# A change to a kernel

A Trainium2 kernel in raw Bass. Each change is traced through the code before it is run; then its result is given, and at the end why.

## The inputs

From the reference program:

~~~python
D_MODEL = 2048
BATCH = 1
SEQ = 256
DEPTH = 2
CHUNK = 64
N_MIXERS = 2
N_A = (DEPTH + 1) // 2
N_B = DEPTH // 2
RMS_EPS = 1e-6
A_HEAD = 64
A_HEADS = D_MODEL // A_HEAD
A_DECAY_LORA = max(32, int(round(1.8 * D_MODEL ** 0.5 / 32)) * 32)
A_AAA_LORA = max(32, int(round(1.8 * D_MODEL ** 0.5 / 32)) * 32)
A_MV_LORA = max(32, int(round(1.3 * D_MODEL ** 0.5 / 32)) * 32)
A_GATE_LORA = max(32, int(round(0.6 * D_MODEL ** 0.8 / 32)) * 32)
A_GN_EPS = A_HEAD * 1e-5
B_HEADS = 16
B_HEAD_DIM = 128
B_KV_RANK = 512
B_IDX_HEADS = 8
B_IDX_DIM = 128
TOPK_MAX = 256
Q_BLOCK = 128
B_Q_W = B_HEADS * B_HEAD_DIM
B_QI_W = B_IDX_HEADS * B_IDX_DIM
B_IN_W = B_Q_W + B_KV_RANK + B_QI_W + B_IDX_DIM + B_IDX_HEADS
B_SCALE = B_HEAD_DIM ** -0.5
B_IDX_W_SCALE = (B_IDX_HEADS ** -0.5) * (B_IDX_DIM ** -0.5)
D_FF = ((8 * D_MODEL // 3 + 255) // 256) * 256
kernel_name = 'hybrid_rwkv7_dsa_adaln_encoder'
~~~

The reference program's inputs, by name, type and shape:

~~~text
x: float32 [1, 256, 2048]
c: float32 [1, 2048]
ada_w: float32 [2, 2048, 12288]
ada_b: float32 [2, 12288]
a_mu: float32 [1, 6, 2048]
a_w_rkv: float32 [1, 3, 2048, 2048]
a_w0: float32 [1, 2048]
a_w1: float32 [1, 2048, 96]
a_w2: float32 [1, 96, 2048]
a_a0: float32 [1, 2048]
a_a1: float32 [1, 2048, 96]
a_a2: float32 [1, 96, 2048]
a_v0: float32 [0, 2048]
a_v1: float32 [0, 2048, 64]
a_v2: float32 [0, 64, 2048]
a_g1: float32 [1, 2048, 256]
a_g2: float32 [1, 256, 2048]
a_k_k: float32 [1, 2048]
a_k_a: float32 [1, 2048]
a_r_k: float32 [1, 32, 64]
a_ln_w: float32 [1, 2048]
a_ln_b: float32 [1, 2048]
a_w_o: float32 [1, 2048, 2048]
b_w_in: float32 [1, 2048, 3720]
b_kv_norm: float32 [1, 512]
b_kidx_norm: float32 [1, 128]
b_w_uk: float32 [1, 16, 128, 512]
b_w_uv: float32 [1, 16, 512, 128]
b_w_o: float32 [1, 2048, 2048]
f_w1: float32 [2, 2048, 5632]
f_w3: float32 [2, 2048, 5632]
f_w2: float32 [2, 5632, 2048]
final_norm: float32 [2048]
~~~

## The kernel

This version passes the check below. Parts that the changes do not touch are left out, as marked.

~~~python
from contextlib import ExitStack
import concourse.bass as bass
from concourse import mybir
P = 128
T = 256
D = 2048
KT = D // P
FF = 5632
FT = FF // P
HD = 64
C = 64
NC = T // C
COLS = 256
UK = 4
UNIT = UK * COLS
RAW, SPL = 8, 4
# ... lines 17 to 45 left out
class Evac:
# ... lines 47 to 57 left out
    def small_out(self, act, i, g, used):
# ... lines 59 to 61 left out
        p.nc.scalar.activation(self.small[:, g], p.ps[:, 2 * g:2 * g + 2, T:2 * T], ACT.Copy).then_inc(p.s(f"small_out{g}"), 1)
# ... lines 63 to 87 left out
        at = 16 * self.scale + k
# ... lines 89 to 93 left out
        at = 16 * self.shift + k
# ... lines 95 to 98 left out
        at = 16 * self.shift + k
        p.nc.vector.scalar_tensor_tensor(p.act_lo[:, k, :], p.nt[:, k % 4, :], p.mod[:, at:at + 1],
                                         p.act_hi[:, k, :].bitcast(F32), ADD, SUB).then_inc(p.s("act_ready"), 1)
class Mixed:
# ... lines 103 to 113 left out
    def m1(self, act, k, c):
# ... lines 115 to 117 left out
        p.nc.scalar.activation(p.m1[:, c % 2:c % 2 + 1, :], p.hpad[:, bass.ds(k, 1), 1:T + 1], ACT.Copy,
# ... lines 119 to 124 left out
    def copy(self, act, k, c):
        p = self.p
        act.wait_ge(p.s("mixed"), k + (self.m0 + 1))
        p.nc.scalar.activation(self.hi[:, bass.ds(k, 1), :], p.mixf[:, c:c + 1, :], ACT.Copy).then_inc(p.s("act_hi"), 1)
# ... lines 129 to 136 left out
    def low(self, dve, k, c=None):
        p = self.p
        c = k % 4 if c is None else c
# ... lines 140 to 156 left out
class MixedWhole:
# ... lines 158 to 160 left out
    def act_one(self, act, mu, k, step, c):
        p = self.p
        act.wait_ge(p.s("mixed"), step + (self.m0 - 1))
        p.nc.scalar.activation(p.m1[:, c % 2:c % 2 + 1, :], p.hpad[:, bass.ds(k, 1), 1:T + 1], ACT.Copy,
# ... lines 165 to 182 left out
class ToScratch(Evac):
# ... lines 184 to 192 left out
    def pool(self, pool):
        p = self.p
        with pool.Fori(0, self.n) as i:
# ... lines 196 to 199 left out
class AddGated(Evac):
# ... lines 201 to 230 left out
    def scaled(self, act, m):
        p = self.p
        p.nc.scalar.activation(p.fin[:, bass.ds(m, 1), :], p.x[:, bass.ds(m, 1), :], ACT.Copy,
# ... lines 234 to 251 left out
    def last_act(self, act):
# ... lines 253 to 259 left out
        act.sem_inc(p.s("small_out1"), 1)
        act.sem_inc(p.s("group_taken1"), 1)
# ... lines 262 to 273 left out
class Glu(Evac):
# ... lines 275 to 278 left out
    def act(self, act, i, g, used):
# ... lines 280 to 285 left out
        else:
            act.wait_ge(s("hidden"), i + (self.c + 2))
            nc.scalar.activation(p.hid_hi[:, bass.ds(i * 2, 2), :], p.hf[:], ACT.Copy).then_inc(s("hid_hi"), 1)
# ... lines 289 to 307 left out
class ToProj(Evac):
# ... lines 309 to 314 left out
    def dve_end(self, dve):
# ... lines 316 to 319 left out
        dve.sem_inc(p.s("proj_done"), 1)
# ... lines 321 to 328 left out
class Linear:
# ... lines 330 to 342 left out
        self.stretches, at = [], 0
# ... lines 344 to 351 left out
    def over(self, eng, lo, hi, body):
        if hi - lo == 1:
            body(lo)
        elif hi > lo:
            with eng.Fori(lo, hi) as i:
# ... lines 357 to 361 left out
    def sync(self, sp):
# ... lines 363 to 365 left out
        def raw_pair(i, source, a, r):
            for u in range(RAW):
                if source is not None:
                    sp.wait_ge(s("unit_split"), i * 8 + (self.s0 + u + 1))
                    p.load_unit(sp, u, source(i, u))
                if a is not None and u % 4 == 1:
# ... lines 372 to 425 left out
        at = 1 if self.order or s0 == 0 else 0
# ... lines 427 to 437 left out
    def vector(self, dve):
# ... lines 439 to 457 left out
        for lo, hi, a in self.stretches:
            def body(i, tail=False):
                for u in range(4, 7):
                    p.split_lo(dve, i, u, s0, size)
                if a is not None:
# ... lines 463 to 465 left out
                if tail and evac.by_tile:
                    if a is not None:
# ... lines 468 to 476 left out
                for u in range(4):
                    if a is not None and u == 3:
# ... lines 479 to 486 left out
            def ordered():
# ... lines 488 to 490 left out
                if a is not None:
# ... lines 492 to 499 left out
                if a is not None:
# ... lines 501 to 512 left out
            if a is not None and (a + 2 * (hi - lo)) % 16 == 0:
# ... lines 514 to 547 left out
        at = 0
# ... lines 549 to 561 left out
class Loras:
# ... lines 563 to 610 left out
    def take(self, act, n):
# ... lines 612 to 615 left out
        if q == 2:
            nc.scalar.activation(self.out(q, t), o, ACT.Copy).then_inc(s("lora_taken"), 1)
# ... lines 618 to 622 left out
    def scalar(self, act):
# ... lines 624 to 631 left out
        nc.scalar.activation(p.lhid[0:96, 1, :], ps[0:96, 5, 0:T], ACT.Copy).then_inc(s("lora_taken"), 1)
# ... lines 633 to 645 left out
        at = slice(ADA_LORA, ADA_FIRST)
# ... lines 647 to 684 left out
    def tensor(self, pe):
        p, nc, s, ps = self.p, self.p.nc, self.p.s, self.p.ps
        for n, units, kt, cols, banks, done in self.inner:
# ... lines 688 to 702 left out
            pe.sem_inc(s("lora_in"), 1)
# ... lines 704 to 707 left out
class Entry:
# ... lines 709 to 813 left out
    def m1(self, act, q, k):
# ... lines 815 to 817 left out
        at = 16 * self.inputs[q][0] + k
        p.nc.scalar.activation(p.m1[:, n % 2, :], p.hpad[:, k, 1:T + 1], ACT.Copy, scale=p.omu[:, at:at + 1]).then_inc(p.s("mix_m1"), 1)
# ... lines 820 to 824 left out
        to = p.mixf[:, k % 4, :] if q else self.inputs[0][1][:, k, :]
        at = PV_MU + 16 * self.inputs[q][0] + k
        p.nc.vector.scalar_tensor_tensor(to, p.hpad[:, k, 0:T], p.pv[:, at:at + 1], p.m1[:, n % 2, :], MUL,
                                         ADD).then_inc(p.s("mixed"), 1)
    def high(self, act, k):
        p = self.p
        act.wait_ge(p.s("mixed"), self.nth(1, k) + 1)
        p.nc.scalar.activation(self.inputs[1][1][:, k, 0, :], p.mixf[:, k % 4, :], ACT.Copy).then_inc(p.s("act_hi"), 1)
# ... lines 833 to 843 left out
    def scalar(self, act):
# ... lines 845 to 866 left out
        nc.scalar.activation(p.ada_ring[:, 0, 0:2 * 512], p.ps[:, 0:2, :].rearrange("p b t -> p (b t)"), ACT.Copy).then_inc(s("group_taken0"), 1)
        act.sem_inc(s("small_out0"), 1)
        act.sem_inc(s("small_out1"), 1)
        act.wait_ge(s("first_used"), 2 * KT)
        nc.scalar.activation(p.ada_ring[:, 1, 0:2 * 512], p.ps[:, 4:6, :].rearrange("p b t -> p (b t)"), ACT.Copy).then_inc(s("rest_taken"), 1)
    def vector(self, dve):
# ... lines 873 to 920 left out
        dve.sem_inc(s("ada_loaded0"), 16 * KT)
        dve.sem_inc(s("ada_loaded1"), 16 * KT)
# ... lines 923 to 926 left out
    def tensor(self, pe):
# ... lines 928 to 947 left out
        with pe.Fori(1, KT // 4) as i:
# ... lines 949 to 951 left out
class Attention:
# ... lines 953 to 958 left out
    def __init__(self, prog, following):
# ... lines 960 to 965 left out
        self.taken = prog.cgs_of_proj
# ... lines 967 to 976 left out
    def pool(self, pool):
        pool.sem_inc(self.p.s("cleared"), 1)
# ... lines 979 to 982 left out
    def sync(self, sp):
# ... lines 984 to 988 left out
        def more(n):
# ... lines 990 to 996 left out
        for n in range(self.early):
            more(n)
        for k in range(HEADS):
# ... lines 1000 to 1002 left out
            for h, what in self.plan[k]:
                if what:
                    more(h)
# ... lines 1006 to 1013 left out
    def take_expanded(self, act, h):
        p, s = self.p, self.p.s
        act.wait_ge(s("vhp"), h + 1)
        p.nc.scalar.activation(p.kv[:, h].rearrange("p a t -> p (a t)"), p.ps[:, 1 + h % 2, :], ACT.Copy).then_inc(s("kv"), 1)
# ... lines 1018 to 1037 left out
    def scalar(self, act):
# ... lines 1039 to 1042 left out
        for g in range(2):
            act.wait_ge(s(f"group_taken{g}"), self.taken - 2)
# ... lines 1045 to 1050 left out
        nc.scalar.activation(p.small_beside_proj[:, 0], ps[:, 4:6, T:2 * T], ACT.Copy).then_inc(s("key_small"), 1)
# ... lines 1052 to 1069 left out
        for k in range(HEADS):
# ... lines 1071 to 1075 left out
            nc.scalar.activation(p.pT[k % 2][:], ps[:, 6 + k % 2, 0:3 * P], ACT.Copy).then_inc(s("pT"), 1)
# ... lines 1077 to 1085 left out
    def take_out(self, act, k):
        p, s = self.p, self.p.s
        act.wait_ge(s("outp"), k + 1)
        p.nc.scalar.activation(p.hid_hi[:, k:k + 1, :], p.ps[:, 3:4, 0:T], ACT.Copy).then_inc(s("o_hi"), 1)
# ... lines 1090 to 1118 left out
    def vector(self, dve):
# ... lines 1120 to 1149 left out
        for n in range(TOPK // 8):
            for qt in range(2):
                src = (p.wrk if n else p.sco)[:, qt, 0:width[qt]]
                if n:
                    dve.wait_ge(s("taken"), 2 * (n - 1) + qt + 1)
                nc.vector.max(p.top8[:, qt, :], src).then_inc(s("top8"), 1)
            for qt in range(2):
                src = (p.wrk if n else p.sco)[:, qt, 0:width[qt]]
                dve.wait_ge(s("top8"), 2 * n + qt + 1)
                nc.vector.match_replace(p.wrk[:, qt, 0:width[qt]], p.top8[:, qt, :], src, TAKEN).then_inc(s("taken"), 1)
        barr = (p.barr[:, 0:P], p.barr[:, P:P + T])
        for qt in range(2):
            dve.wait_ge(s("taken"), TOPK // 4 - 1 + qt)
# ... lines 1163 to 1228 left out
    def output_unit(self, pe, u):
        p, s = self.p, self.p.s
        if u == 0:
            pe.wait_ge(s("group_taken0"), self.taken)
# ... lines 1233 to 1311 left out
class Program:
# ... lines 1313 to 1333 left out
    def s(self, name):
        if name not in self.sems:
            self.sems[name] = self.nc.alloc_semaphore(name)
        return self.sems[name]
# ... lines 1338 to 1341 left out
    def arm(self, eng, names):
        for name in names:
            eng.sem_inc(self.s(name), 1)
    def layout(self):
        nc = self.nc
        at = [16512]
        def place(name, shape, dt=F32, offset=None):
# ... lines 1349 to 1351 left out
            if offset is None:
# ... lines 1353 to 1393 left out
        more = v("first_ring", [P, 2, D], o_split + 4 * SPL * UNIT)
        self.first_ring = [self.ada_ring[:, 0, :], self.ada_ring[:, 1, :], more[:, 0, :], more[:, 1, :]]
# ... lines 1396 to 1413 left out
        self.R = []
# ... lines 1415 to 1422 left out
        for j in range(2):
# ... lines 1424 to 1430 left out
            b["bon"] = [rw(f"bon{q}_{j}", [P, T]) for q in range(2)]
            for n in ("XE", "BF"):
# ... lines 1433 to 1441 left out
            for n in ("be", "ka", "vb", "g", "Ls", "Pn", "q1", "rk", "kk", "k2", "rb", "y", "yc", "yr", "yo"):
# ... lines 1443 to 1476 left out
    def load_first(self, sp, phase):
        if phase is None:
# ... lines 1479 to 1481 left out
    def split_hi(self, act, i, u, s0, p0, n):
# ... lines 1483 to 1486 left out
        self.nc.scalar.activation(self.whi[:, u % SPL, 0:n], self.raw[:, u, 0:n], ACT.Copy).then_inc(self.s("hi_ready"), 1)
# ... lines 1488 to 1537 left out
        at = slice(16 * piece, 16 * piece + 16)
# ... lines 1539 to 1582 left out
    def rwkv(self, loras):
        nc, s, ps, R = self.nc, self.mixing_sem, self.ps, self.R
# ... lines 1585 to 1602 left out
        L = KT // 2
        TILES = (2 * KT - (ADA_FIRST - ADA_LORA)) // L
# ... lines 1605 to 1609 left out
        def at(eng, i, name, j):
            wait(eng, name, i * 2 + (j + 1 + one(name)))
# ... lines 1612 to 1622 left out
        def sync(sp):
# ... lines 1624 to 1634 left out
            def tiles(i):
                for j in range(2):
                    for n in ("bon", "vb", "kka"):
# ... lines 1638 to 1644 left out
            def body(i, more):
                ada(i, 4, 5)
                ada(i + 1, 0, 1, 2)
                if more:
# ... lines 1649 to 1662 left out
            with sp.Fori(0, L - 2) as i:
                body(i, True)
            loras.sync_rest(sp, range(4))
            body(L - 2, False)
            loras.sync_rest(sp, range(4, 8))
            ada(L - 1, 4, 5)
            gates(L - 1)
        def scalar(act):
            def copy(name, dst, src, scale=1.0):
                nc.scalar.activation(dst, src, ACT.Copy, scale=scale).then_inc(s(name), 1)
            def col(i, first, j):
                return self.pv[:, bass.ds(i * 2 + (first + j), 1)]
            def prep_v(i):
                for j in range(2):
                    b = R[j]
                    act.wait_ge(s(f"in_loaded{j}"), i * 32 + 32)
                    past(act, i, "ka")
                    nc.scalar.activation(b["q1"][:], b["in"][:, 1, :], ACT.Copy, scale=col(i, PV_KK, j)).then_inc(s("q1"), 1)
            def prep_square(i):
                for j in range(2):
                    at(act, i, "q1", j)
                    nc.scalar.activation(R[j]["kk"][:], R[j]["q1"][:], ACT.Square).then_inc(s("sq"), 1)
            def prep_values(i):
                for j in range(2):
                    past(act, i, "VK")
                    copy("vb", R[j]["vb"][:], R[j]["in"][:, 2, :])
            def prep_exp(i):
                for j in range(2):
                    b = R[j]
                    at(act, i, "Ls", j)
                    past(act, i, "Pi_end")
                    nc.scalar.activation(b["Pi"][:, :, 1:], chunks(b["Ls"][:]), ACT.Exp, scale=DEC).then_inc(s("Pi"), 1)
                    nc.scalar.activation(b["Pn"][:], b["Ls"][:], ACT.Exp, scale=-DEC).then_inc(s("Pn"), 1)
            def prep_sums(i):
                for j in range(2):
                    at(act, i, "bon", j)
                    past(act, i, "kkn")
                    nc.scalar.activation(R[j]["rk"][:], bank(j, 0), ACT.Relu, bias=self.cst[:, 4:5]).then_inc(s("ssc"), 1)
            def prep_norm(i):
                for j in range(2):
                    at(act, i, "ssc", j)
                    nc.scalar.activation(R[j]["rk"][:], R[j]["rk"][:], ACT.Ln, scale=65536.0, bias=self.cst[:, 5:6]).then_inc(s("lnk"), 1)
                for j in range(2):
                    at(act, i, "lnk", j)
                    nc.scalar.activation(R[j]["rk"][:], R[j]["rk"][:], ACT.Exp, scale=-0.5, bias=self.cst[:, 2:3]).then_inc(s("rkn"), 1)
            def take_y(i):
                for j in range(2):
                    at(act, i, "Yp", j)
                    past(act, i, "yg")
                    b = R[j]
                    if j == 0:
                        nc.scalar.activation(b["yc"][:], bank(j, 0), ACT.Copy).then_inc(s("y0"), 1)
                    else:
                        nc.scalar.activation(b["yc"][H[1]], bank(j, 0)[H[0]], ACT.Copy)
# ... lines 1717 to 1727 stand in the diff
                    at(act, i, "lnv", j)
                    nc.scalar.activation(R[j]["yr"][:], R[j]["yr"][:], ACT.Exp, scale=-0.5).then_inc(s("rsv"), 1)
            def rounded(i):
                for j in range(2):
                    at(act, i, "yg", j)
                    nc.scalar.activation(self.hid_hi[:, bass.ds(i * 2 + j, 1), :], R[j]["yo"][:].unsqueeze(1), ACT.Copy).then_inc(s("y_hi"), 1)
            def keep(i):
                for j in range(2):
                    at(act, i, "al", j)
                    past(act, i, "Yp")
                    b = R[j]
                    if j == 0:
                        copy("kept", b["rho_al_kept"][:, 1:NC], b["rho_al"][:, 1:NC])
                    else:
                        nc.scalar.activation(b["rho_al_kept"][H[1], 1:NC], b["rho_al"][H[0], 1:NC], ACT.Copy)
                        copy("kept", b["rho_al_kept"][H[0], 1:NC], b["rho_al"][H[1], 1:NC])
            def evac(i, name, dst, b):
                for j in range(2):
                    at(act, i, name + "p", j)
                    copy(name, R[j][dst][:], two(j, b))
            def stage_M(i, post):
                if post:
                    take_y(i - 1)
                for j in range(2):
                    at(act, i, "M1p", j)
                    b = R[j]
                    ends = b["Pi"][:, :, C]
                    if j == 0:
                        copy("Pi_end", b["Pi_end"][:, 0:NC], ends)
                    else:
                        nc.scalar.activation(b["Pi_end"][H[1], 0:NC], ends[H[0]], ACT.Copy)
                        copy("Pi_end", b["Pi_end"][H[0], 0:NC], ends[H[1]])
            def stage_N(i, post, prep):
                if prep:
                    prep_v(i + 1)
                evac(i, "DX2", "DX2", 2)
                if prep:
                    prep_square(i + 1)
                if post:
                    centred_square(i - 1)
# ... lines 1768 to 1773 stand in the diff
                    log_variance(i - 1)
                evac(i, "D8B", "D8B", 2)
                if post:
                    inverse_root(i - 1)
                if prep:
                    prep_values(i + 1)
                    prep_exp(i + 1)
                evac(i, "TZ16", "DX2", 2)
                keep(i)
                if not prep:
                    at(act, i, "kept", 0)
                    self.split_hi(act, 0, 2, s0, p0, UNIT)
                evac(i, "TZ32", "DX4", 2)
                if prep:
                    prep_sums(i + 1)
            def stage_C(i, post, prep):
                for c in range(NC):
                    for j in range(2):
                        act.wait_ge(s("Rp"), i * 8 + (2 * c + j + 1))
                        copy("R", R[j]["Rr"][:], bank(j, 2, slice(c * HD, (c + 1) * HD)))
                    if prep and c == 0:
                        prep_norm(i + 1)
                    if c < NC - 1:
                        for j in range(2):
                            act.wait_ge(s("Sp"), i * 6 + (2 * c + j + 1))
                            nc.scalar.activation(R[j]["S"][:], bank(j, 1, slice(c * HD, (c + 1) * HD)), ACT.Copy,
                                                 scale=R[j]["Pi_end"][:, c:c + 1]).then_inc(s("S"), 1)
                    elif post:
                        rounded(i - 1)
            nc.scalar.preload_act_table_set("natural_log_exp_and_others")
            gate = loras.taken_first
            loras.take(act, gate)
            prep_v(0)
            prep_square(0)
            loras.take(act, gate + 1)
            prep_values(0)
            loras.take(act, gate + 2)
            prep_exp(0)
            loras.take(act, gate + 3)
            loras.take(act, gate + 4)
            prep_sums(0)
# ... lines 1815 to 1820 stand in the diff
            stage_M(1, True)
            for i in range(1, L - 2, 2):
                stage_N(i, True, True)
                stage_C(i, True, True)
                stage_M(i + 1, True)
                stage_N(i + 1, True, True)
                stage_C(i + 1, True, True)
                stage_M(i + 2, True)
            stage_N(L - 1, True, False)
            stage_C(L - 1, True, False)
            take_y(L - 1)
            centred_square(L - 1)
            log_variance(L - 1)
            inverse_root(L - 1)
            rounded(L - 1)
        def vector(dve):
            def tt(name, out, a, b, op):
                nc.vector.tensor_tensor(out, a, b, op).then_inc(s(name), 1)
            def col(i, first, j):
                return self.pv[:, bass.ds(i * 2 + (first + j), 1)]
            def prep_a(i):
                for j in range(2):
                    b = R[j]
                    dve.wait_ge(s(f"in_loaded{j}"), i * 32 + 32)
                    past(dve, i, "Pn")
                    nc.vector.tensor_tensor_scan(b["Ls"][:], self.carry[:], b["in"][:, 3, :], 0.0, MUL, ADD).then_inc(s("Ls"), 1)
            def prep_b(i, j):
                b = R[j]
                r, k, v, sw, a = (b["in"][:, n, :] for n in range(5))
                nc.vector.tensor_scalar(b["k2"][:], a, col(i, PV_KA, j), self.omka[:, bass.ds(i * 2 + j, 1)], MUL, ADD).then_inc(s("t1"), 1)
                at(dve, i, "t1", j)
                tt("k2", b["k2"][:], b["k2"][:], k, MUL)
                at(dve, i, "k2", j)
                nc.vector.scalar_tensor_tensor(b["rb"][:], r, col(i, PV_RK, j), b["k2"][:], MUL, MUL).then_inc(s("rb"), 1)
            def prep_c(i, q):
                for j in range(2):
                    at(dve, i, "rbs", j)
                    past2(dve, i, "yb")
                    tt("bon", R[j]["bon"][q][:], bank(j, 0, RIGHT), R[j]["in"][:, 2, :], MUL)
            def prep_d(i, j):
                b = R[j]
                at(dve, i, "Pn", j)
                past(dve, i, "M2p")
                past(dve, i, "kept")
                tt("rho", b["rho_al"][:, :, 1], chunks(b["in"][:, 0, :]), b["Pi"][:, :, 1:], MUL)
                past(dve, i, "D8Bp")
                tt("ka", b["ka"][:], b["k2"][:], b["Pn"][:], MUL)
            def prep_e(i, j):
                b = R[j]
                at(dve, i, "rkn", j)
                tt("kkn", b["kk"][:], b["q1"][:], b["rk"][:], MUL)
                at(dve, i, "kkn", j)
                tt("kka", b["q1"][:], b["kk"][:], b["in"][:, 4, :], MUL)
# ... lines 1874 to 1876 left out
            def stage_M(i):
                for j in range(2):
                    b = R[j]
                    at(dve, i, "M1p", j)
                    tt("XE", b["XE"][:], pairs_of(j, 1), bc_pairs(self.m_XE), MUL)
                    at(dve, i, "M3p", j)
                    tt("Dd", b["Dd"][:], heads4(bank(j, 3)), bc(self.m_D), MUL)
                rest_of_M3(i)
                for j in range(2):
                    b = R[j]
                    at(dve, i, "XE", j)
                    tt("P1", b["W"][:], bc(self.ident64), b["XE"][:, :, 0], SUB)
# ... lines 1889 to 1892 left out
            def keys(i):
                for j in range(2):
                    at(dve, i, "M2p", j)
                    tt("BF", R[j]["BF"][:], pairs_of(j, 0), bc_pairs(self.m_BF), MUL)
            def normed(i):
                for j in range(2):
                    b = R[j]
                    at(dve, i, "rsv", j)
                    tt("yn", b["y"][:], b["yc"][:], b["yr"][:], MUL)
            def gated_in(i, q):
                for j in range(2):
                    b = R[j]
                    at(dve, i, "yn", j)
                    at(dve, i, "bon", j)
                    nc.vector.scalar_tensor_tensor(b["y"][:], b["y"][:], col(i, PV_LNW, j), b["bon"][q][:], MUL, ADD).then_inc(s("yb"), 1)
# ... lines 1908 to 1933 left out
            def stage_N(i, q, post, prep):
                keys(i)
                if prep:
                    prep_a(i + 1)
                adas(i, 2)
                grow(i, "P2", 3, ADD, "P1")
                if prep:
                    for j in range(2):
                        prep_b(i + 1, j)
                grow(i, "P3", 3, ADD, "P2")
                grow(i, "P4", 3, ADD, "P3")
                if post:
                    normed(i - 1)
                    gated_in(i - 1, 1 - q)
                grow(i, "W32", 1, SUB, "P4")
                if prep:
                    prep_c(i + 1, 1 - q)
                adas(i, 3, 4)
                if i >= 2:
                    remainder(i - 2)
                adas(i, 5)
                grow(i, "W64", 3, SUB, "W32")
            def stage_C(i, post, prep):
                for c in range(NC):
                    for j in range(2):
                        dve.wait_ge(s("Up"), i * 8 + (2 * c + j + 1))
                        nc.vector.tensor_copy(R[j]["Uu"][:], bank(j, 3, slice(c * HD, (c + 1) * HD))).then_inc(s("U"), 1)
                    if c == 0:
                        if prep:
                            for j in range(2):
                                prep_d(i + 1, j)
                        ada_sums(i)
                    if c in (1, 2) and prep:
                        prep_e(i + 1, c - 1)
                    if prep and c % 2:
                        adas(i + 1, c // 2)
                    if c == 2 and post:
                        gated(i - 1)
            prep_a(0)
            for j in range(2):
                nc.vector.memset(R[j]["Pi"][:, :, 0:1], 1.0).then_inc(s("Pi_first"), 1)
            dve.wait_ge(s("Pi_first"), 2)
            for j in range(2):
                prep_b(0, j)
            prep_c(0, 0)
            for j in range(2):
                prep_d(0, j)
                prep_e(0, j)
            stage_M(0)
            adas(0, 0, 1)
            stage_N(0, 0, False, True)
            stage_C(0, False, True)
            stage_M(1)
            for i in range(1, L - 2, 2):
                stage_N(i, 1, True, True)
                stage_C(i, True, True)
                stage_M(i + 1)
# ... lines 1991 to 1996 stand in the diff
            dve.wait_ge(s("ada_half"), L * HALVES)
            dve.sem_inc(s("ada_added"), L * TILES)
            for u in range(2):
                dve.sem_inc(s(f"ada_loaded{u}"), 8 * (L * TILES + (ADA_FIRST - ADA_LORA)))
            at(dve, L - 1, "Yp", 0)
            for u in range(2):
                self.split_lo(dve, 0, u, s0, UNIT)
            normed(L - 1)
            gated_in(L - 1, 1)
            gated(L - 1)
            remainder(L - 1)
            self.split_lo(dve, 0, 2, s0, UNIT)
        def tensor(pe):
            def go():
                pe.sem_inc(s("go"), 1)
            def both(o, lhsT, rhs, start=True, stop=True, turned=0):
                for h in range(2):
                    last = nc.tensor.matmul(o[H[h ^ turned]], lhsT[H[h]], rhs[H[h]], start=start, stop=stop, skip_group_check=True)
                return last
            ones64 = self.ones[:, 0:HD]
            def mm4(j, b, side, lhsT, rhs):
                o = bank(j, b, side)
                for c in range(NC):
                    last = both(o[:, c * HD:(c + 1) * HD], lhsT[:, c], rhs[:, c])
                return last
            def turn4(j, b, side, src, ident):
                o = bank(j, b, side)
                for c in range(NC):
                    last = both(o[:, c * HD:(c + 1) * HD], src[:, c], ident)
                return last
            def beside4(b, side, lhsT, rhs, name=None):
                for c in range(NC):
                    for j in range(2):
                        last = both(bank(j, b, side)[:, c * HD:(c + 1) * HD], lhsT(j)[:, c], rhs(j, c), turned=j)
                        if name and c == NC - 1:
                            last.then_inc(s(name), 1)
            def prep(i, j):
                b = R[j]
                at(pe, i, "sq", j)
                at(pe, i, "rb", j)
                go()
                both(bank(j, 0), ones64, b["kk"])
                both(bank(j, 0, RIGHT), ones64, b["rb"]).then_inc(s("rbs"), 1)
            def pairs(b, lhsT, name):
                for c in range(NC):
                    for j in range(2):
                        last = both(ps[:, 4 * j + b, c * P:(c + 1) * P], lhsT(j)[:, c], R[j]["rho_al"][:, c].rearrange("p q n -> p (q n)"), turned=j)
                        if c == NC - 1:
                            last.then_inc(s(name), 1)
            def var(i, j):
# ... lines 2047 to 2061 stand in the diff
                    for n in names:
                        at(pe, i, n, j)
                    go()
                return needs
            def stage_N(i):
                needs = needs_of(i)
                for j in range(2):
                    b = R[j]
                    needs(j, "XE", "Dd")
                    mm4(j, 2, LEFT, b["XE"][:, :, 0], b["Dd"])
                    mm4(j, 2, RIGHT, b["Dd"], b["XE"][:, :, 0]).then_inc(s("DX2p"), 1)
                needs(1, "vb")
                beside4(1, LEFT, lambda j: chunks(R[j]["vb"][:]), lambda j, c: self.centre64)
                beside4(1, RIGHT, lambda j: chunks(R[j]["ka"][:]), lambda j, c: self.ident64, "VKp")
                for j in range(2):
                    D2, X2 = R[j]["DX2"][:, 0], R[j]["DX2"][:, 1]
                    needs(j, "DX2")
                    mm4(j, 2, LEFT, X2, D2)
                    mm4(j, 2, RIGHT, D2, X2).then_inc(s("DX4p"), 1)
# ... lines 2081 to 2087 stand in the diff
                for j in range(2):
                    if j:
                        at(pe, i, "be_turned", j)
                        go()
                    mm4(j, 2, LEFT, R[j]["DX4"][:, 1], R[j]["DX4"][:, 0]).then_inc(s("D8Bp"), 1)
                for j in range(2):
# ... lines 2094 to 2101 stand in the diff
                for j in range(2):
# ... lines 2103 to 2110 stand in the diff
                for j in range(2):
                    needs(j, "W32")
                    turn4(j, 2, LEFT, R[j]["W"], self.ident64)
                    mm4(j, 2, RIGHT, R[j]["A"][:, 1], R[j]["W"]).then_inc(s("TZ32p"), 1)
                for j in range(2):
                    b = R[j]
# ... lines 2117 to 2123 stand in the diff
                        b = R[j]
                        o = bank(j, 2, col)
                        both(o, b["BF"][:, c, 0], b["VK"][:, 0, c], start=True, stop=False)
                        if c == 1:
                            at(pe, i, "kept", j)
                        pe.wait_ge(s("S"), i * 6 + (2 * (c - 1) + j + 1))
                        go()
                        both(o, b["rho_al_kept"][:, c, 0], b["S"][:], start=False, stop=True).then_inc(s("Rp"), 1)
                    for j in range(2):
# ... lines 2133 to 2143 stand in the diff
                            both(o, b["S"][:], b["rho_al_kept"][:, c, 1], start=False, stop=False)
                        else:
                            at(pe, i, "W64", j)
                        pe.wait_ge(s("R"), i * 8 + (2 * c + j + 1))
                        go()
                        both(bank(j, 3, col), b["W"][:, c], b["Rr"][:], start=True, stop=True).then_inc(s("Up"), 1)
                    for j in range(2):
                        b = R[j]
                        if c < NC - 1:
                            o = bank(j, 1, col)
                            both(o, b["VK"][:, 1, c], b["VK"][:, 0, c], start=True, stop=False)
                            if c:
                                both(o, self.ident64, b["S"][:], start=False, stop=False)
                            pe.wait_ge(s("U"), i * 8 + (2 * c + j + 1))
                            go()
                            both(o, b["D8B"][:, 1, c], b["Uu"][:], start=False, stop=True).then_inc(s("Sp"), 1)
                        else:
                            pe.wait_ge(s("U"), i * 8 + (2 * c + j + 1))
                            go()
                        last = both(bank(j, 0, col), b["Uu"][:], b["XE"][:, c, 1], start=False, stop=True)
                        if c == NC - 1:
                            last.then_inc(s("Yp"), 1)
            gate = loras.taken_first
            for n in range(4):
                loras.product(pe, gate + n)
            pe.wait_ge(s("lora_taken"), 3 + gate)
            for j in range(2):
                prep(0, j)
# ... lines 2172 to 2191 stand in the diff
                pe.wait_ge(self.s("unit_split"), s0 + u + 1)
                pe.wait_ge(s("y_lo"), UK * (u + 1))
                self.multiply(u, UK, UK * u, KT, COLS, ((0, P), (P, 2 * P)), self.hid, (0, 1)).then_inc(self.s("unit_used"), 1)
        return Stage(sync, scalar, vector, tensor)
    def ffn(self, layer, pieces, following):
        I = self.i
        runs = ((0, 16), (16, 16), (32, 12))
        phases = []
        for t0, nt in runs:
            phases.append((dict(source=self.unit_sources(I["up"][layer, 4 * t0:4 * (t0 + nt)]), size=UNIT), nt // 2, UK))
            phases.append((dict(source=self.unit_sources(I[f"down{t0}"][layer]), size=nt // 4 * COLS), 4, nt // 4))
        linears, up = [], None
        for n, (phase, pairs, kt) in enumerate(phases):
            after = phases[n + 1][0] if n + 1 < len(phases) else following
            if n % 2 == 0:
                prepare = None if n else Normed(self, 6 * layer + 3, 6 * layer + 4)
                up = Glu(self, pairs)
                linears.append(Linear(self, phase, pairs, after, self.act, prepare, up, pieces[n], order=None if n else GROUPS_LAST))
            else:
                linears.append(Linear(self, phase, pairs, after, self.hid, None, AddGated(self, 6 * layer + 5, n == 5, n == 5, n == 5 and layer == 1),
                                      pieces[n], kt, ready=up))
        return linears
    def ffn_first(self, layer):
        return dict(source=GROUPS_LAST.source(self.unit_sources(self.i["up"][layer])), size=UNIT)
    def build(self):
        I = self.i
        rkv = [dict(source=self.unit_sources(I["w_kv"][q - 1]), size=UNIT) if q else None for q in range(3)]
        w1, a1, g1 = (I[n][0].rearrange("(k p) n -> p k n", p=P) for n in ("a_w1", "a_a1", "a_g1"))
        def lora_inner(i, u):
            if u < 2 or u >= 6:
                return (w1 if u < 2 else a1)[:, (u % 2) * 8:(u % 2 + 1) * 8, :], (8, 96)
            return g1[:, (u - 2) * 4:(u - 1) * 4, :], (4, 256)
        w_o = dict(source=self.unit_sources(I["w_oa"]))
        halves = (self.act, self.hid, self.act)
        entry = Entry(self, I["w_r"], rkv[1], ((0, self.first_mix), (2, halves[1])))
        phases, before = [entry], entry
        for q in (1, 2):
            after = Mixed(self, 3, halves[2]) if q == 1 else MixedWhole(self, [(1, self.lmix[0]), (5, self.lmix[2])])
            phases.append(Linear(self, rkv[q], 4, rkv[2] if q == 1 else dict(source=lora_inner), halves[q], None,
                                 ToScratch(self, q, 4), [(0, 4, 8 * q + 24)], beside=(after,), ready=before))
            before = after
        loras = Loras(self, w_o)
        phases += [loras, self.rwkv(loras)]
        for name in ("squared", "square_added", "sums_zeroed", "x_added", "normed", "sigmoid", "silu", "hid_hi", "cleared", "tile_done", "half_gated"):
            self.s(name)
        self.together(*phases)
        if self.stop in (1, 2):
            return
        local = self.mixing_only | {"first_rows_stored", "rows_stored", "gate_stored", "lora_in", "lora_out",
                                    "lora_taken", "native_used", "lora_mods", "lora_rows0", "lora_rows1", "lora_rows2"} | set(ENTRY_ONLY)
        self.nc.clear_and_free_semaphores([self.sems.pop(n) for n in sorted(local)])
        hid = self.hid
        dsa_in = dict(source=GROUPS_LAST.source(self.unit_sources(I["w_in"])), size=UNIT)
# ... lines 2245 to 2303 left out
~~~

## The check

Each version is built for the chip and then run in the instruction-level simulator with its race detector on. The run must end, and the outputs must be finite and agree with the reference within bounds. A version can fail by a data race, a semaphore race, a deadlock, NaN or inf, wrong values, a read of memory that it has not written, or a refusal by the build. The simulator fills memory that was never written with NaN and refuses most reads of bytes that still belong to an earlier tile. The race detector takes semaphore waits and drains, with what follows from them, as order. Queue order serves between TensorE's matmuls and transposes, except in the row-tile case below; on another engine it does not order a compute instruction's write after an earlier compute instruction's read, whatever the distance. It also counts as data races, when nothing orders them, two engines on one PSUM bank and 32-partition quadrant, reads included; two matmuls from different row tiles of one tiling mode into one bank and quadrant; and two Pool instructions in which different Q7 cores both read or both write the same 16 partitions, the cores being counted from each operand's start partition. A wait on an engine's compute instruction covers its earlier compute instructions. Most reads of SBUF or PSUM bytes last written under another tensor's name are refused, padding included.

## Change 1, to the kernel above

~~~diff
--- before.py
+++ after.py
@@ -1717,11 +1717,11 @@
                         nc.scalar.activation(b["yc"][H[0]], bank(j, 0)[H[1]], ACT.Copy).then_inc(s("y0"), 1)
             def centred_square(i):
                 for j in range(2):
-                    at(act, i, "y0", j)
+                    at(act, i + 1, "y0", j)
                     nc.scalar.activation(R[j]["yr"][:], R[j]["yc"][:], ACT.Square).then_inc(s("ycsq"), 1)
             def log_variance(i):
                 for j in range(2):
-                    at(act, i, "varp", j)
+                    at(act, i + 1, "varp", j)
                     nc.scalar.activation(R[j]["yr"][:], bank(j, 0), ACT.Ln, scale=1.0 / HD, bias=self.cst[:, 1:2]).then_inc(s("lnv"), 1)
             def inverse_root(i):
                 for j in range(2):
@@ -1768,6 +1768,9 @@
                 evac(i, "DX4", "DX4", 2)
                 evac(i, "VK", "VK", 1)
                 if not prep:
+                    for name in ("sq", "ssc"):
+                        act.wait_ge(s(name), 2 * L)
+                        act.sem_inc(s(name), 2)
                     self.split_hi(act, 0, 0, s0, p0, UNIT)
                     self.split_hi(act, 0, 1, s0, p0, UNIT)
                 if post:
@@ -1815,6 +1818,9 @@
             prep_norm(0)
             for n in range(5, 8):
                 loras.take(act, gate + n)
+            for j in range(2):
+                at(act, 0, "vb", j)
+                nc.scalar.activation(R[j]["yr"][:], R[j]["vb"][:], ACT.Copy).then_inc(s("ycsq"), 1)
             stage_M(0, False)
             stage_N(0, False, True)
             stage_C(0, False, True)
@@ -1991,6 +1997,9 @@
                 stage_N(i + 1, 0, True, True)
                 stage_C(i + 1, True, True)
                 stage_M(i + 2)
+            for name in ("rb", "bon"):
+                dve.wait_ge(s(name), 2 * L)
+                dve.sem_inc(s(name), 2)
             stage_N(L - 1, 1, True, False)
             stage_C(L - 1, True, False)
             remainder(L - 2)
@@ -2047,15 +2056,14 @@
                 at(pe, i, "ycsq", j)
                 go()
                 both(bank(j, 0), ones64, R[j]["yr"]).then_inc(s("varp"), 1)
-            def stage_M(i, taken):
+            def stage_M(i):
                 at(pe, i, "be", 1)
                 go()
                 be = lambda j: chunks(R[j]["be"][:])
                 pairs(1, be, "M1p")
                 beside4(3, LEFT, lambda j: R[j]["rho_al"][:, :, 0], lambda j, c: be(j)[:, c], "M3p")
-                if taken is not None:
-                    at(pe, taken, "y0", 1)
-                    go()
+                at(pe, i, "y0", 1)
+                go()
                 pairs(0, lambda j: chunks(R[j]["ka"][:]), "M2p")
             def needs_of(i):
                 def needs(j, *names):
@@ -2081,7 +2089,7 @@
                 for j in range(2):
                     needs(j, "P1", "A")
                     mm4(j, 3, LEFT, R[j]["DX2"][:, 0], R[j]["W"]).then_inc(s("P2p"), 1)
-            def stage_W(i, more):
+            def stage_W(i):
                 needs = needs_of(i)
                 needs(1, "DX4")
                 beside4(2, RIGHT, lambda j: chunks(R[j]["be"][:]), lambda j, c: self.minus64, "be_turned")
@@ -2094,8 +2102,7 @@
                     needs(j, "P2")
                     mm4(j, 3, LEFT, R[j]["DX4"][:, 0], R[j]["W"]).then_inc(s("P3p"), 1)
                 needs(1, "D8B")
-                if more:
-                    prep(i + 1, 0)
+                prep(i + 1, 0)
                 for j in range(2):
                     needs(j, "P3")
                     mm4(j, 3, LEFT, R[j]["D8B"][:, 0], R[j]["W"]).then_inc(s("P4p"), 1)
@@ -2103,8 +2110,7 @@
                     needs(j, "P4")
                     turn4(j, 2, LEFT, R[j]["W"], self.ident64)
                     mm4(j, 2, RIGHT, R[j]["A"][:, 0], R[j]["W"]).then_inc(s("TZ16p"), 1)
-                if more:
-                    prep(i + 1, 1)
+                prep(i + 1, 1)
                 for j in range(2):
                     needs(j, "TZ16", "VK")
                     mm4(j, 1, LEFT, R[j]["DX2"][:, 0], R[j]["DX2"][:, 1]).then_inc(s("W32p"), 1)
@@ -2117,7 +2123,7 @@
                     needs(j, "TZ32")
                     mm4(j, 3, LEFT, b["DX4"][:, 0], b["DX4"][:, 1]).then_inc(s("W64p"), 1)
                     both(bank(j, 2, slice(0, HD)), b["BF"][:, 0, 0], b["VK"][:, 0, 0]).then_inc(s("Rp"), 1)
-            def stage_C(i, more):
+            def stage_C(i):
                 for c in range(NC):
                     col = slice(c * HD, (c + 1) * HD)
                     for j in range(2) if c else ():
@@ -2133,11 +2139,8 @@
                         b = R[j]
                         o = bank(j, 0, col)
                         if c == 0:
-                            if more:
-                                at(pe, i + 1, "bon", j)
-                                at(pe, i + 1, "ssc", j)
-                            else:
-                                at(pe, i - 1, "lnv", j)
+                            at(pe, i + 1, "bon", j)
+                            at(pe, i + 1, "ssc", j)
                             go()
                         both(o, b["VK"][:, 0, c], b["BF"][:, c, 1], start=True, stop=False)
                         if c:
@@ -2172,20 +2175,17 @@
             for n in range(4, 8):
                 loras.product(pe, gate + n)
             pe.wait_ge(s("lora_taken"), loras.groups_taken)
-            stage_M(0, None)
-            stage_N(0)
-            with nc.Fori(0, L - 1, engines=[pe.engine], hint_back_edge=True, head_slot={pe.engine: 0}) as i:
-                stage_W(i, True)
-                stage_C(i, True)
-                stage_M(i + 1, i)
-                stage_N(i + 1)
-                at(pe, i + 1, "BF", 1)
+            pe.sem_inc(s("y0"), 2)
+            with nc.Fori(0, L, engines=[pe.engine], hint_back_edge=True, head_slot={pe.engine: 0}) as i:
+                stage_M(i)
+                stage_N(i)
+                at(pe, i, "BF", 1)
                 for j in range(2):
                     var(i, j)
-            stage_W(L - 1, False)
-            stage_C(L - 1, False)
+                stage_W(i)
+                stage_C(i)
             for j in range(2):
-                var(L - 1, j)
+                var(L, j)
             at(pe, L - 1, "lnv", 0)
             pe.wait_ge(self.s("group_taken0"), c0 + 1)
             for u in range(3):
~~~

### Trace

1. The hunks, in order.
- ACT `centred_square` and `log_variance` wait one group later, on `y0` and `varp`.
- ACT `stage_N` with `not prep` waits `sq` and `ssc` at 2L, then adds 2 to each.
- ACT prelude copies `vb` into `yr`, adding 2 to `ycsq`.
- DVE, before its last `stage_N`, waits `rb` and `bon` at 2L and adds 2 to each.
- PE `stage_M` always waits `y0`. `stage_W` always runs `prep(i + 1, ...)`, which writes bank 0 of each half. `stage_C` always waits `bon` and `ssc` of i+1; the `lnv` wait goes.
- PE driver: `y0` is armed with 2, one loop of L trips runs M, N, BF wait, var, W, C, and `var(L)` follows.

2. PE order. L is KT // 2 = 8. The old sequence was M0 N0, then W0 C0 M1 N1 var(0), W1 C1 M2 N2 var(1), up to W7 C7 var(7). The new one is M0 N0 var(0) W0 C0, M1 N1 var(1) W1 C1, up to W7 C7 var(8). New var(i) stands where old var(i-1) stood, and only the var of trip 0 is extra. Matmul order is otherwise kept, except for the two extra `prep(8, j)`.

3. `y0` count. `at` waits `i * 2 + (j + 1 + one(name))`; the body of `one` is left out, so the printed increments set the count. PE adds 2. In trip 0, `at(pe, i, "y0", 1)` needs 2 and has it. In trip 1 it needs 4, which is `take_y(0)` of both halves, as the old `taken = 0` demanded. In trip 7 it needs 16, reached by `take_y(6)`. ACT `centred_square(0)` needs 3 and 4. Can an ACT increment meet PE's first wait? ACT takes `y0` only after `at(act, i, "Yp", j)`, and PE increments `Yp` in `stage_C(0)`, after both its `sem_inc` and that wait. The increments are ordered.

4. `ycsq` and `varp`. The prelude gives `ycsq` 2, so var(0) needs 1 and 2. `centred_square(0)` brings 3 and 4, which var(1) wants. var(8) needs 17 and 18, and the total is 2 + 16 = 18. `varp` totals 18, and `log_variance(7)` wants 17 and 18. No trip comes up short. `lnv` keeps its count, so the `at(pe, L - 1, "lnv", 0)` after the loop still holds.

5. New write of `yr`. The copy follows `at(act, 0, "vb", j)`, so `vb` has been written. Both names come from the same `[P, T]` list. A Copy between two SBUF tiles is legal on ScalarE. var(0) then reads written bytes. The next write of `yr` is `centred_square(0)`, after a wait on `Yp(0)`, which PE issues later than var(0), so PE's read is covered. `prep_values(1)` overwrites `vb` after `past(act, i, "VK")`; `VK(0)` is an ACT instruction later than the copy, so the wait covers the copy's read. Whether `yr` sits over bytes used by the loras at that moment is in left-out layout lines. All eight takes are issued earlier in the prelude.

6. Bank 0 in trip 0. M2p fills all 512 columns of bank 0 and of bank 4. Does var(0) overwrite products that DVE has yet to read? `at(pe, i, "BF", 1)` comes first, and BF of half 1 covers half 0. ACT has no read of bank 0 pending: `prep_sums(0)` precedes `rkn`, which DVE awaited in `prep_e` before the loop. `log_variance` is not issued for trip 0, so nobody takes that result. `prep(1, 0)` overwrites it on the same engine with start set.

7. A middle trip, i = 3. var(3) waits `ycsq` at 7 and 8, from `centred_square(2)`. ACT reads bank 0 in `log_variance(2)` before `evac(i, "D8B", ...)`, and PE reaches `prep(4, 0)` after `needs(1, "D8B")`. That D8B wait covers the read, so neither collision nor overwrite arises. It is the same chain as before.

8. Last trip, fake counts. `sq`, `ssc`, `rb` and `bon` each reach 16 by the printed `prep_*` calls 0 to 7. ACT and DVE wait 16 and make it 18. PE `prep(8, j)` wants `sq` and `rb` at 17 and 18; `stage_C(7)` wants `bon` and `ssc` at 17 and 18. Deadlock? ACT adds right after evacuating DX4 and VK, before D8B, and PE asks after D8B. DVE adds before `stage_N(7)`. Neither addition waits on `prep(8)`. Each semaphore has one incrementing engine, and its 16 is awaited before the 2 are added, so other waits of at most 16 stay sound.

9. Removed `lnv` wait. It protected the bank 0 read in `log_variance(6)` from the start-set matmuls of `stage_C(7)`. Now `prep(8, 0)` writes even earlier. `log_variance(6)` is issued before D8B(7), and PE waits D8B(7) of half 1 before `prep(8, 0)`. Closed for both halves. BF(7) was also waited. The RIGHT half written by `prep(8)` has no reader, because no `prep_c(8)` exists; the Yp matmuls restart the LEFT half with `start=True`.

10. Operands of `prep(8, j)`: `kk` and `rb`, with no new producer. `kk` was last written by `kkn(7)`, and `at(dve, i, "kkn", j)` comes before `kka`. PE's `at(pe, i, "be", 1)` in M(7) should follow that, though the lines producing `be` are left out. `rb(7)` was awaited by `prep(7, j)` itself. The values are finite.

11. Could those bytes have another owner by then? ACT runs `split_hi(act, 0, 0, ...)` and `split_hi(act, 0, 1, ...)` into `whi` just after the fake increments and before D8B. `at(act, i, "kept", 0)` before the third split hints that some split slots share bytes with per-head tensors. If a slot lay over `kk` or `rb`, PE would read `whi` data under an old name. The placement lines are left out, so this stays open and unproved.

12. After the loop, var(8) writes bank 0 after `ycsq` 17, which follows `take_y(7)`'s read through `y0` 17, and likewise for half 1. The extra `rbs` and `go` increments have no printed waiter that they could release early.

13. Weighing: every printed count, bank handover and operand closes. The riskiest new access is `prep(L, j)`, which writes bank 0 beside `log_variance(L-2)` and reads `kk` and `rb` late. `needs(1, "D8B")` closes the first part; the second depends on unseen placement. The forecast is a pass, with a stale-owner read as the leading alternative.

Verdict before the run: it passes the check (chance of passing: 70 in 100).

### Result

The version passed the check. It also gave the right result on a Trainium2 chip.

## Why change 1 passed

A near version read memory that it had not written, or went out of bounds:

~~~text
RuntimeError: Attempt to read data for sbuf tensor yr0_138 (id: 95) accessed memory that's potentially conflicting with
  - lmix1_94 (line 1355, 
~~~

From that version to this one:

~~~diff
--- before.py
+++ after.py
@@ -1819,4 +1819,7 @@
             for n in range(5, 8):
                 loras.take(act, gate + n)
+            for j in range(2):
+                at(act, 0, "vb", j)
+                nc.scalar.activation(R[j]["yr"][:], R[j]["vb"][:], ACT.Copy).then_inc(s("ycsq"), 1)
             stage_M(0, False)
             stage_N(0, False, True)
@@ -2174,5 +2177,4 @@
             pe.wait_ge(s("lora_taken"), loras.groups_taken)
             pe.sem_inc(s("y0"), 2)
-            pe.sem_inc(s("ycsq"), 2)
             with nc.Fori(0, L, engines=[pe.engine], hint_back_edge=True, head_slot={pe.engine: 0}) as i:
                 stage_M(i)
~~~

Moving `var(i, j)` inside a loop of L trips makes trip 0 run it before any `centred_square`. Its matmul, `both(bank(j, 0), ones64, R[j]["yr"])`, therefore reads `yr` when no group has produced one.

The result of that product is thrown away, but the read still needs bytes that belong to `yr`. The line that supplies them is the ACT prelude copy, `nc.scalar.activation(R[j]["yr"][:], R[j]["vb"][:], ACT.Copy).then_inc(s("ycsq"), 1)`.

The near version lacks that copy and only satisfies the wait with `pe.sem_inc(s("ycsq"), 2)`. PE then passes `at(pe, i, "ycsq", j)` and reads `yr0_138`, which the message reports as conflicting with `lmix1_94`. The space had served an input of the loras. The deciding rule is the check's: most reads of bytes last written under another tensor's name are refused, this matmul's read of `yr` among them.

The copy waits for `vb`, writes `yr` in both halves and raises `ycsq` to 2. Values 1 and 2 then release `var(0)`. `centred_square(i)` adds the counts that `var(i + 1)` wants, up to 18 for `var(L, j)` with L = 8. The bank 0 result of trip 0 has no reader, because `log_variance(0)` waits on `varp` at 3 and 4. The chip run was also right.

The trace in hindsight. The forecast was right. Step 5 decided it: it found the copy that makes `var(0)` read written bytes. Step 4 gave the matching counts, 2 + 16 = 18 for `ycsq`.



Step 5 left open whether `yr` shares bytes with the loras; the near message settles that it does, with `lmix1_94`. The pass settles for the simulator that the copy is ordered after the lora reads. Step 11 rested on left-out placement; the pass shows no refused read of `kk` or `rb` in `prep(8, j)`. Step 10 rested partly on unseen producers of `be`. Step 13 ranked `prep(L, j)` as riskiest, while the near run points at `yr` in trip 0.

To carry over. When a peeled stage is folded into a loop so that its first trip works on nothing, check that each operand it reads has been written under its own name, as well as that its semaphore has been raised; a discarded result does not excuse the read.
